# A change to a kernel

A Trainium2 kernel in raw Bass. Each change is traced through the code before it is run; then its result is given, and at the end why.

## The inputs

From the reference program:

~~~python
D_MODEL = 1024
BATCH = 1
SEQ = 256
DEPTH = 1
D_MIX = D_MODEL
ATTN_HEAD_DIM = 64
ATTN_HEADS = (D_MIX // 2) // ATTN_HEAD_DIM
ATTN_KV_HEADS = 2
ATTN_WIDTH = ATTN_HEADS * ATTN_HEAD_DIM
ATTN_KV_WIDTH = ATTN_KV_HEADS * ATTN_HEAD_DIM
WINDOW = 128
BLOCK = 128
ROPE_THETA = 10000.0
GLA_HEADS = 4
GLA_WIDTH = D_MIX - ATTN_WIDTH
GLA_DV = GLA_WIDTH // GLA_HEADS
GLA_DK = GLA_DV // 2
GLA_QK_WIDTH = GLA_HEADS * GLA_DK
GLA_GATE_RANK = 16
GLA_GATE_TAU = 16.0
GLA_CHUNK = 64
D_FF = 2816
PLE_DIM = 256
EPS = 1e-6
IN_SIZES = (ATTN_WIDTH, ATTN_KV_WIDTH, ATTN_KV_WIDTH,
            GLA_QK_WIDTH, GLA_QK_WIDTH, GLA_WIDTH, GLA_GATE_RANK, GLA_WIDTH)
D_IN = sum(IN_SIZES)
DEPTH_2 = 2
N_AB_LAYERS = (DEPTH_2 + 1) // 2
N_C_LAYERS = DEPTH_2 // 2
M_HEADS = 4
M_QK_DIM = 64
M_V_DIM = 128
M_CHUNK = 64
GATE_SOFTCAP = 15.0
G_HEADS = 4
G_K_DIM = 128
G_V_DIM = 128
G_CHUNK = 64
SHORT_CONV = 4
C_HEADS = 8
C_K_DIM = D_MODEL // C_HEADS
C_V_DIM = D_MODEL // C_HEADS
C_CHUNK = 32
def setup_inputs(seed=0):
    out = dict(first_inputs(seed))
    for name, value in second_inputs(seed + 1).items():
        if name != "x":
            out[name + "_2"] = value
    return out
def setup_inputs(seed=0):
    import zlib
    import numpy as np
    out = dict(_drawn_inputs(seed))
    spreads = {}
    factors = {'q_norm': 6.104,
     'k_norm': 5.215,
     'attn_sinks': 31.34,
     'ple_gate_norm': 3.801,
     'ffn_conv_b_2': 2.739}
    for name, (base, spread) in spreads.items():
        noise = np.random.default_rng([zlib.crc32(name.encode()), seed]).standard_normal(out[name].shape)
        drawn = base * np.exp(spread * noise) if base else spread * noise
        out[name] = __import__('jax').numpy.asarray(drawn.astype(out[name].dtype))
    for name, factor in factors.items():
        out[name] = (out[name] * factor).astype(out[name].dtype)
    return out
~~~

## The kernel

This version passes the check below. Parts that the changes do not touch are left out, as marked.

~~~python
from contextlib import ExitStack
import numpy as np
import concourse.bass as bass
from concourse import mybir
F32 = mybir.dt.float32
F32R = mybir.dt.float32r
U32 = mybir.dt.uint32
ALU = mybir.AluOpType
ACT = mybir.ActivationFunctionType
AX_X = mybir.AxisListType.X
P = 128
SEQ = 256
NT = SEQ // P
D = 1024
KC = D // P
# ... lines 16 to 19 left out
BANK = 512
# ... lines 21 to 62 left out
    def after(self, name):
        if self.numbered is None:
            return self.sem("pe_done"), 1
        s, n = self.numbered[name]
        return self.sem(s), n
def build(nc, A, out, numbered, stop=None):
    const_at, _ = shape_constants()
    ctx = ExitStack()
    with ctx:
        steps = Steps(nc, ctx, numbered)
        after = steps.after
        def sb(name, shape, dt=F32):
            return ctx.enter_context(nc.sbuf_tensor(name, shape, dt))
        def sem(name):
            return ctx.enter_context(nc.semaphore(name))
# ... lines 78 to 80 left out
        xh = sb("xh", [P, KC, SEQ], F32R)
        xl = sb("xl", [P, KC, SEQ], F32R)
# ... lines 83 to 87 left out
        small = sb("small", [P, 1792])
        zero_r = sb("zero_r", [P, P], F32R)
        arena = sb("arena", [P, 13824])
        psum = ctx.enter_context(nc.psum_tensor("psum", [P, 8, BANK], F32))
# ... lines 92 to 100 left out
        def bank(b, a=0, n=BANK):
            return psum[:, b, a:a + n]
# ... lines 103 to 108 left out
        nrm = arena[:, 11776:13824].rearrange("p (t d) -> p t d", t=NT)
# ... lines 110 to 114 left out
        lo_done = sem("lo_done")
        used = sem("used")
# ... lines 117 to 141 left out
        def pool_gain(pool, name):
# ... lines 143 to 146 left out
            for v in GAINS[n][1]:
                pool.dma_start(gain[:, n % 2, at:at + v.shape[0]], v.partition_broadcast(P)).then_inc(gains_in[n % 2], 16)
# ... lines 149 to 161 left out
        first_slot, total_slots = {}, 0
        for part, slots in PARTS:
            first_slot[part] = total_slots
            total_slots += slots
        def sp_slot(sp, s, i, shape, parts):
            if not (isinstance(i, int) and s + RING * i < RING):
                sp.wait_ge(lo_done, 2 * (s - RING) + 2 + 2 * RING * i)
# ... lines 169 to 198 left out
        def split_hi(act, p, shape=(4, 512), i=0):
            if p % 2 == 0:
                act.wait_ge(loaded[(p // 2) % RING], 32 * (p // 2 // RING + 1) + 32 * i)
            if not (isinstance(i, int) and p + 2 * RING * i < RING):
                act.wait_ge(used, p - RING + 1 + 2 * RING * i)
            r, hi, _ = piece_of(p, shape)
            nc.scalar.activation(hi, r, ACT.Copy).then_inc(hi_done, 1)
        def split_lo(dve, p, shape=(4, 512), i=0):
            dve.wait_ge(hi_done, p + 1 + 2 * RING * i)
            r, hi, lo = piece_of(p, shape)
            nc.vector.tensor_tensor(lo, r, hi.bitcast(F32), ALU.subtract).then_inc(lo_done, 1)
        def weights(p, a, b):
            return (whi[:, p % RING, 0:a * b].rearrange("p (a b) -> p a b", a=a),
                    wlo[:, p % RING, 0:a * b].rearrange("p (a b) -> p a b", a=a))
        def three(pe_out, sh, sl, mh, ml, start, stop):
            nc.tensor.matmul(pe_out, sh, mh, start=start, stop=False, skip_group_check=True)
            nc.tensor.matmul(pe_out, sh, ml, start=False, stop=False, skip_group_check=True)
            return nc.tensor.matmul(pe_out, sl, mh, start=False, stop=stop, skip_group_check=True)
        def pe_turn(pe, X, t, b, to, tile, ready):
            pe.wait_ge(*after(ready))
            for c in range(4):
                last = nc.tensor.transpose(bank(to, c * P, P), tile[:, t, b * BANK + c * P:b * BANK + c * P + P], ident)
            last.then_inc(*steps.did("pe", f"{X}.T{t}{b}"))
        def turned(t, b, at):
            return (bank(at).rearrange("p (c t) -> p c t", c=4),
                    xh[:, 4 * b:4 * b + 4, t * P:t * P + P], xl[:, 4 * b:4 * b + 4, t * P:t * P + P])
        def act_turn(act, X, t, b, at):
            src, hi, _ = turned(t, b, at)
            act.wait_ge(*after(f"{X}.T{t}{b}"))
            nc.scalar.activation(hi, src, ACT.Copy).then_inc(*steps.did("act", f"{X}.xh{t}{b}"))
        def dve_turn(dve, X, t, b, at):
            src, hi, lo = turned(t, b, at)
            dve.wait_ge(*after(f"{X}.xh{t}{b}"))
            nc.vector.tensor_tensor(lo, src, hi.bitcast(F32), ALU.subtract).then_inc(*steps.did("dve", f"{X}.xl{t}{b}"))
        half_power = few.take(64)
        junk, junk2 = few.take(1), few.take(1)
        def pool_rstd(pool, name, total, n, count, scratch):
            nc.gpsimd.tensor_scalar(scratch, total, 1.0 / count, EPS, ALU.mult, ALU.add)\
                .then_inc(*steps.did("pool", f"{name}.mean"))
            pool.wait_ge(*after(f"{name}.mean"))
# ... lines 239 to 241 left out
        POST = {"abo": "abp", "ffn2": "ffn2p", "hgo": "hgp", "ffn3": "ffn3p"}
        BANKS = [(t, b) for t in range(NT) for b in range(2)]
        sums = {}
        def row_sums(X):
            if X not in sums:
                sums[X] = (few.take(4), few.take(NT), few.take(NT))
            return sums[X]
        def cut(tile, t, b):
            return tile[:, t, b * BANK:b * BANK + BANK]
        def product_ready(prev, t, b):
            if (t, b) == (1, 1):
                return used, 2 * (first_slot[prev] + dict(PARTS)[prev])
            return after(f"{prev}.acc{t}{b}")
        def act_squares(act, src, total, t, b, done):
# ... lines 256 to 270 stand in the diff
                for b in range(2):
                    wait_h(act, prev, t, b)
                    act_squares(act, cut(h, t, b), total, t, b, f"{X}.ss{t}{b}")
            def scale(t, b):
                act.wait_ge(*after(f"{X}.r{t}"))
                act.wait_ge(*after(f"{X}.w{t}{b}"))
# ... lines 277 to 287 stand in the diff
                act_turn(act, X, 1, b, 2 + b)
        def wait_h(eng, prev, t, b):
            if prev == "x":
                if b == 0:
                    eng.wait_ge(x_in[t], 16)
# ... lines 293 to 303 stand in the diff
                        .then_inc(*steps.did("pool", f"{Y_}.{ss}m{t}"))
                    pool.wait_ge(*after(f"{Y_}.{ss}{t}1"))
                    pool.wait_ge(*after(f"{Y_}.{ss}m{t}"))
                    nc.gpsimd.tensor_scalar(m, total[:, 2 * t + 1:2 * t + 2], 1.0 / D, m, ALU.mult, ALU.add)\
                        .then_inc(*steps.did("pool", f"{Y_}.{ss}n{t}"))
                    pool.wait_ge(*after(f"{Y_}.{ss}n{t}"))
                    nc.gpsimd.tensor_tensor(r[:, t:t + 1], m, half_power[:, 0:1], ALU.pow)\
                        .then_inc(*steps.did("pool", f"{Y_}.{'pr' if ss == 'ps' else 'r'}{t}"))
        def dve_between(dve, prev, X):
            def product_gain(t, b):
                g = gain_of(dve, POST[prev])
                dve.wait_ge(*after(f"{prev}.ps{t}{b}"))
                nc.vector.tensor_tensor(cut(nrm, t, b), bank(2 * t + b), g[:, b * BANK:b * BANK + BANK], ALU.mult)\
                    .then_inc(*steps.did("dve", f"{prev}.p{t}{b}"))
            def gated(t, b):
                dve.wait_ge(*after(f"ple.g{t}{b}"))
                nc.vector.tensor_tensor(cut(sgm, t, b), cut(sgm, t, b), cut(emb, t, b), ALU.mult).then_inc(*steps.did("dve", f"ple.m{t}{b}"))
# ... lines 321 to 326 left out
            def add(t):
                for b in range(2):
# ... lines 329 to 336 left out
                    elif prev == "ple":
                        dve.wait_ge(*after(f"ple.m{t}{b}"))
# ... lines 339 to 342 left out
            def gained(t, b):
                g = gain_of(dve, X)
                dve.wait_ge(*after(f"{X}.ss{t}{b}"))
# ... lines 346 to 353 left out
            if prev == "x":
# ... lines 355 to 358 left out
                for t, b in BANKS:
                    dve_turn(dve, X, t, b, 2 * t + b)
                return
            if prev in POST or prev == "ple":
                prepare(1)
# ... lines 364 to 387 stand in the diff
                for n, (hi, lo) in enumerate(parts):
                    if (t, b) == (0, 0):
                        pe.wait_ge(lo_done, p + n + 1)
                    wh, wl = weights(p + n, 1, D)
                    last = three(bank(2 * t + b), hi[:, tok], lo[:, tok], wh[:, 0, col], wl[:, 0, col],
                                 start=(start and n == 0), stop=(n == len(parts) - 1))
                    if (t, b) == (1, 1):
# ... lines 395 to 436 stand in the diff
                    kc = 2 * k + kk
# ... lines 438 to 447 stand in the diff
                pe_piece(pe, p + c, hidh[:, q, c, :], hidl[:, q, c, :], False, i)
        def ffn_loop(eng, body):
            body(0)
            with eng.Fori(1, GROUPS // 2) as i:
# ... lines 452 to 460 stand in the diff
                for half in range(2):
                    q = p + 4 + 6 * half
                    pe_gate_up(pe, n, i * 2 + half + 1, (half + 1) % 2, q, i)
# ... lines 464 to 470 left out
        def act_hidden(act, n, g, q, p, i):
            G0 = n * GROUPS
            first = isinstance(g, int) and g == 0
            act.wait_ge(used, p + 2 * RING * i - (0 if first else 2))
            if n < 2:
                nc.scalar.activation(sg[:, q], psum[:, 4 + 2 * q:6 + 2 * q, 0:256], ACT.Silu).then_inc(sg_ready, 1)
# ... lines 477 to 508 left out
        def act_hid_hi(act, n, g, q, p, i):
            act.wait_ge(hp_ready, g + n * GROUPS + 1)
            if not (isinstance(g, int) and g < 2):
                act.wait_ge(used, p - 6 + 2 * RING * i)
# ... lines 513 to 539 left out
        def dve_ffn(dve, n, following):
# ... lines 541 to 557 left out
            first_pieces(split_lo, dve, following, (0, 1))
            dve_hid_lo(dve, n, g, 0)
            if n == 1:
                dve_turn_p(dve)
            first_pieces(split_lo, dve, following, (2, 3))
        def rows(a):
            return a.rearrange("p (b n) -> p b n", b=2)
        def first_pieces(split, eng, st, which):
            for k in which if st in stages else ():
                if st in ("ple", "ab"):
                    first, shape = (2 * first_slot["emb"], (2, D)) if st == "ple" else (2 * first_slot["ab"], (8, 16))
                    split(eng, first + k, shape if k < 2 else (4, 512) if st == "ab" else (2, D))
                else:
                    split(eng, 2 * first_slot[st] + k)
        ALL = slice(None)
# ... lines 573 to 606 left out
        def piece_at(part, u):
            return 2 * (first_slot[part] + 2 * u)
# ... lines 609 to 616 left out
        eT = arena[:, 0:3072].rearrange("p (s k n) -> p s k n", s=3, k=8)
        a_ss, a_r = few.take(20), few.take(20)
# ... lines 619 to 628 stand in the diff
            pe_unit(pe, piece_at(X, 2), columns=[(0, bank(5, 0, 256), True), (128, bank(5, 256, 256), False)],
                    rows=[(256, 272, [bank(6, 0, 16), bank(6, 16, 16)], (True, False))], shape=(4, 272))
        def act_a_rows(act):
            act.wait_ge(used, piece_at("mix0", 2))
            sq = sqa.rearrange("p (t n) -> p t n", t=NT)
            nc.scalar.activation(sq[:, :, 0:512], psum[:, 0:2, :], ACT.Square).then_inc(*steps.did("act", "a.sq"))
            nc.scalar.activation(sq[:, :, 512:640], psum[:, 2:4, 0:128], ACT.Square).then_inc(*steps.did("act", "a.sk"))
            nc.scalar.activation(av, psum[:, 2:4, 128:256], ACT.Copy).then_inc(*steps.did("act", "a.v"))
        def pool_a(pool):
            pool.wait_ge(*after("a.ss"))
            pool_rstd(pool, "a.r", a_ss, 20, 64, a_r)
        def dve_a_sums(dve):
            sq = sqa.rearrange("p (t n) -> p t n", t=NT)
            ss = a_ss.rearrange("p (t k) -> p t k", t=NT)
            dve.wait_ge(*after("a.sk"))
            nc.vector.tensor_reduce(ss, sq.rearrange("p t (k d) -> p t k d", d=64), AX_X, ALU.add)\
                .then_inc(*steps.did("dve", "a.ss"))
        def dve_a_rows(dve):
# ... lines 647 to 663 left out
            for name, n, out_, heads in (("k", kn, kr, 2), ("q", qn, qr, 8)):
# ... lines 665 to 668 left out
                lo, hi = slice(0, 32), slice(32, 64)
                dve.wait_ge(*after(f"a.{name}g"))
                nc.vector.tensor_tensor(o[:, :, :, lo], v[:, :, :, lo], c, ALU.mult).then_inc(*steps.did("dve", f"a.{name}1"))
                nc.vector.tensor_tensor(o[:, :, :, hi], v[:, :, :, hi], c, ALU.mult).then_inc(*steps.did("dve", f"a.{name}2"))
                if name == "q":
                    dve.wait_ge(*after("a.kr"))
                nc.vector.tensor_tensor(t_, v[:, :, :, hi], s, ALU.mult).then_inc(*steps.did("dve", f"a.{name}3"))
                dve.wait_ge(*after(f"a.{name}3"))
                nc.vector.tensor_tensor(o[:, :, :, lo], o[:, :, :, lo], t_, ALU.subtract).then_inc(*steps.did("dve", f"a.{name}4"))
                dve.wait_ge(*after(f"a.{name}4"))
                nc.vector.tensor_tensor(t_, v[:, :, :, lo], s, ALU.mult).then_inc(*steps.did("dve", f"a.{name}5"))
                dve.wait_ge(*after(f"a.{name}5"))
                nc.vector.tensor_tensor(o[:, :, :, hi], o[:, :, :, hi], t_, ALU.add).then_inc(*steps.did("dve", f"a.{name}r"))
# ... lines 682 to 697 left out
        def act_a_turned(act):
            act.wait_ge(*after("a.T"))
            nc.scalar.activation(rows(qT), psum[:, 0:2, :], ACT.Copy).then_inc(*steps.did("act", "a.qT"))
# ... lines 701 to 704 left out
        def pe_a_scores(pe):
            for name in ("a.qT", "a.kT", "g.q", "g.k", "g.glr"):
                pe.wait_ge(*after(name))
            for par in range(2):
                part = slice(64 * par, 64 * par + 64)
# ... lines 710 to 852 left out
        def dve_g_sum(dve):
# ... lines 854 to 856 left out
            for c in range(2):
                part = slice(c * 256, c * 256 + 256)
# ... lines 859 to 872 left out
        def dve_level_l(dve, X, n, half, q, k, e, l, ready=()):
# ... lines 874 to 887 left out
        def pe_g_levels(pe):
            for t in range(NT):
                pe_turn(pe, "mix0o", t, 0, t, mix, "a.mix1")
            for n in range(len(ALL_LEVELS) + 1):
# ... lines 892 to 902 left out
                for par in range(2):
                    part = slice(64 * par, 64 * par + 64)
                    for c in range(2):
# ... lines 906 to 909 left out
                        for t in range(NT):
                            tok = slice(c * 256 + t * P, c * 256 + t * P + P)
# ... lines 912 to 916 left out
        def dve_g_put(dve, n):
            dve.wait_ge(*after(f"g.P{n}"))
            if n == 0:
                nc.vector.tensor_copy(g_cross, psum[:, 4:6, 0:256]).then_inc(*steps.did("dve", "g.put0"))
# ... lines 921 to 931 left out
        def dve_g_levels(dve):
            for n, half in enumerate(ALL_LEVELS):
                ready = ["g.b", "g.q"] if n == 0 else [f"g.l{n - 1}"]
# ... lines 935 to 953 left out
        def act_g_gate(act):
            act.wait_ge(used, piece_at("mix0o", 0))
# ... lines 956 to 975 left out
        def dve_g_out(dve):
# ... lines 977 to 987 left out
            for t in range(NT):
                nc.vector.tensor_tensor(mix[:, t, 512:1024], osq[:, t * 512:t * 512 + 512], sil[:, t, :], ALU.mult)\
                    .then_inc(*steps.did("dve", f"mix0o.n{t}"))
# ... lines 991 to 1021 left out
        def act_mix0(act):
# ... lines 1023 to 1039 left out
            out_splits(split_hi, act, "mix0o", (4, 5))
            act_heads(act, "g", psum[:, 4:6, :], osq.rearrange("p (t n) -> p t n", t=NT), "g.O")
            out_splits(split_hi, act, "mix0o", (6,))
# ... lines 1043 to 1049 stand in the diff
            dve_params(dve)
            split4(split_lo, dve, M(1), which=(2, 3))
            split4(split_lo, dve, M(2), (4, 272))
            dve_a_sums(dve)
            split4(split_lo, dve, M(3), which=(0, 1))
# ... lines 1055 to 1067 left out
            out_splits(split_lo, dve, "mix0o", (4, 5))
            dve_g_out(dve)
# ... lines 1070 to 1076 stand in the diff
                    last = nc.tensor.transpose(bank(6, c * 256 + t * P, P), p_rows[:, t, c * P:c * P + P], ident)
            last.then_inc(*steps.did("pe", "emb.T"))
        def act_turn_p(act):
            act.wait_ge(*after("emb.T"))
            act.wait_ge(used, 2 * (first_slot["emb"] - 1))
            nc.scalar.activation(hidh[:, 1], bank(6).rearrange("p (c t) -> p c t", c=2), ACT.Copy).then_inc(*steps.did("act", "emb.xh"))
        def dve_turn_p(dve):
            dve.wait_ge(*after("emb.xh"))
            nc.vector.tensor_tensor(hidl[:, 1], bank(6).rearrange("p (c t) -> p c t", c=2), hidh[:, 1].bitcast(F32), ALU.subtract)\
                .then_inc(*steps.did("dve", "emb.xl"))
        def pe_ple(pe):
            pe.wait_ge(*after("emb.xl"))
            p = 2 * first_slot["emb"]
            for c in range(2):
                pe.wait_ge(lo_done, p + c + 1)
                wh, wl = weights(p + c, 1, D)
                for t, b in BANKS:
                    tok, col = slice(t * P, t * P + P), slice(b * BANK, b * BANK + BANK)
# ... lines 1095 to 1104 stand in the diff
        def act_ple(act):
            total = emb_sums[0]
            act.wait_ge(used, 2 * first_slot["ple"])
            for t in range(NT):
                nc.scalar.activation(rows(sgm[:, t, :]), made(t), ACT.Square, accum_out=total[:, t:t + 1])\
# ... lines 1110 to 1116 stand in the diff
            for t in range(NT):
                pool.wait_ge(*after(f"emb.ss{t}"))
                pool_rstd(pool, f"emb.r{t}", total[:, t:t + 1], 1, D, r[:, t:t + 1])
        def dve_ple(dve):
            _, r = emb_sums
            g = gain_of(dve, "emb")
            out_splits(split_lo, dve, "ple", (2, 3))
            for t in range(NT):
                dve.wait_ge(*after(f"emb.r{t}"))
# ... lines 1126 to 1132 stand in the diff
        Y = {"dk": arena[:, 0:1024], "dq": arena[:, 1024:2048], "dv": arena[:, 2048:3072], "mqk": arena[:, 8192:9216]}
        krow, qrow, vb = arena[:, 3072:4096], arena[:, 4096:5120], arena[:, 5120:6144]
# ... lines 1135 to 1148 left out
        def spread_heads(a, t=None):
            return a.rearrange("p (t k) -> p t k", k=4).unsqueeze(3).broadcast_to([P, a.shape[1] // 4, 4, P])
        def conv_banks(name):
            return {"mqk": (0, 1), "dk": (0, 1), "dq": (6, 7), "dv": (0, 1)}[name]
        def conv_tap(name, k, c):
            if name == "mqk":
# ... lines 1155 to 1165 stand in the diff
            for c in range(4):
                last = nc.scalar.activation(Y[name][:, c * 256:c * 256 + 256], bank(b[c // 2], (c % 2) * 256, 256), ACT.Identity,
# ... lines 1168 to 1178 left out
                last.then_inc(*steps.did("dve", f"{name}.c{k}"))
        def act_conv_silu(act, name):
# ... lines 1181 to 1199 stand in the diff
            z, src = by_t(gz), bank(7, 0, 32).rearrange("p (t n) -> p t n", t=NT)
            b = spread["ab_m_gate_bias_2"].unsqueeze(1).broadcast_to([P, NT, 8])
# ... lines 1202 to 1233 left out
        def pe_gate_sums(pe):
# ... lines 1235 to 1250 left out
            pe.wait_ge(*after("gate.col"))
# ... lines 1252 to 1256 left out
        def dve_gate_rows(dve):
            dve.wait_ge(*after("gate.cum"))
            nc.vector.tensor_copy(gcum, bank(7, 0, 16)).then_inc(*steps.did("dve", "gate.col"))
            dve.wait_ge(*after("gate.col"))
# ... lines 1261 to 1295 left out
        def dve_m_v(dve):
            dve.wait_ge(used, ab_p["mv"] + 4)
# ... lines 1298 to 1301 left out
        def pe_m_scores(pe):
# ... lines 1303 to 1305 left out
            for par in range(2):
                part = slice(64 * par, 64 * par + 64)
# ... lines 1308 to 1347 left out
        def dve_m_norm(dve):
            dve.wait_ge(*after("m.sq"))
            nc.vector.tensor_reduce(m_ss, m_sq.rearrange("p (k d) -> p k d", d=P), AX_X, ALU.add).then_inc(*steps.did("dve", "m.ss"))
# ... lines 1351 to 1409 left out
        def dve_delta_matrices(dve):
            dve.wait_ge(*after("dE"))
            for name, b, dst in (("dNT", 2, dNT), ("dat", 4, dat)):
                dve.wait_ge(*after(f"{name}.p"))
                nc.vector.tensor_tensor(by_t(dst), psum[:, b:b + 2, :], by_t(dE), ALU.mult).then_inc(*steps.did("dve", name))
# ... lines 1415 to 1434 left out
        def act_delta_start(act):
            for name, dst, b in (("dN", dN, 0), ("dX", dX, 2)):
                act.wait_ge(*after(f"{name}.T"))
                nc.scalar.activation(by_t(dst), psum[:, b:b + 2, :], ACT.Copy).then_inc(*steps.did("act", name))
# ... lines 1439 to 1503 left out
        def dve_delta_out(dve):
# ... lines 1505 to 1528 left out
            nc.vector.tensor_reduce(d_ss, d_sq.rearrange("p (k d) -> p k d", d=P), AX_X, ALU.add).then_inc(*steps.did("dve", "d.ss"))
# ... lines 1530 to 1534 left out
            dve.wait_ge(*after("ab.last"))
            for t in range(NT):
                nc.vector.tensor_tensor(mix[:, t, 512:1024], mix[:, t, 512:1024], gtmp[:, t * 512:t * 512 + 512], ALU.mult)\
                    .then_inc(*steps.did("dve", f"abo.n{t}"))
        def pe_ab(pe):
# ... lines 1540 to 1548 left out
            pe.wait_ge(*after("dq.c0"))
# ... lines 1550 to 1569 left out
        def pe_turn_after(pe):
            for k in range(4):
                if k == 0:
                    pe.wait_ge(*after("d.o1"))
                pe_out(pe, "abo", k)
            for t in range(NT):
                pe_turn(pe, "abo", t, 1, 6 + t, mix, f"abo.n{t}")
# ... lines 1577 to 1585 stand in the diff
            S("dk", (0,))
            act_conv_silu(act, "mqk")
# ... lines 1588 to 1606 left out
            act.wait_ge(*after("m.ss"))
            act.wait_ge(*after("m.n"))
            act.wait_ge(used, ab_p["mo"] + 4)
            act.wait_ge(*after("dk.ss"))
            nc.scalar.activation(by_t(arena[:, 9216:10240]), psum[:, 6:8, :], ACT.Sigmoid).then_inc(*steps.did("act", "m.sig"))
            nc.scalar.activation(dE, dE0, ACT.Copy).then_inc(*steps.did("act", "dE"))
            S("dg", (0, 1, 2))
            for name, dst, b in (("kT2", kT2, 4), ("kbT", kbT, 2), ("qT2", qT2, 6)):
                act.wait_ge(*after(f"{name}.T"))
                nc.scalar.activation(rows(dst), psum[:, b:b + 2, :], ACT.Copy).then_inc(*steps.did("act", name))
# ... lines 1617 to 1619 left out
            act.wait_ge(used, ab_p["dg"] + 4)
            act.wait_ge(*after("dat"))
            nc.scalar.activation(by_t(gtmp), psum[:, 6:8, :], ACT.Silu).then_inc(*steps.did("act", "d.gate"))
# ... lines 1623 to 1627 left out
            nc.scalar.activation(by_t(d_sq), mix[:, :, 512:1024], ACT.Square).then_inc(*steps.did("act", "d.osq"))
            out_splits(split_hi, act, "abo", (5,))
# ... lines 1630 to 1642 stand in the diff
            dve_m_v(dve)
            dve_gate_rows(dve)
# ... lines 1645 to 1677 left out
            for n in range(len(SOLVE)):
                dve_delta_level(dve, n)
                if n in (3, 4):
                    out_splits(split_lo, dve, "abo", (n - 3,))
            for t in range(NT):
                dve_turn(dve, "abo", t, 0, 6 + t)
            dve_delta_out(dve)
# ... lines 1685 to 1691 stand in the diff
            pool_delta(pool)
            next_gain(pool, gains)
        HW = 4 * SEQ
# ... lines 1695 to 1703 left out
        hu = lambda n: piece_at("hg", n)
# ... lines 1705 to 1726 left out
        def act_h_forget(act, u):
            act.wait_ge(used, hu(u) + 4)
# ... lines 1729 to 1755 left out
        def act_h_q(act, u):
            act.wait_ge(used, hu(2 + u) + 4)
            nc.scalar.activation(hq[u], wide2(4 + 2 * u), ACT.Silu).then_inc(*steps.did("act", f"hq{u}"))
        def act_h_v(act, u):
            act.wait_ge(used, hu(4 + u) + 4)
            act.wait_ge(*after("hg.T11"))
            nc.scalar.activation(mix[:, :, 512 * u:512 * u + 512], psum[:, 4 + 2 * u:6 + 2 * u, :], ACT.Copy, scale=float(P) ** -0.5)\
                .then_inc(*steps.did("act", f"hv{u}"))
        def act_h_gate(act, u):
            act.wait_ge(used, hu(6 + u) + 4)
# ... lines 1766 to 1773 stand in the diff
            X = f"h{u}"
            if n >= 2:
                pe.wait_ge(*after(f"{X}.put{n - 2}"))
            elif u == 1:
# ... lines 1778 to 1807 left out
        def dve_h_levels(dve, u, pieces):
            X = f"h{u}"
            for n, half in enumerate(ALL_LEVELS):
                if n == 0:
                    ready = [f"hb{u}", f"hq{u}", f"hk{u}", "hb1", "hk1"] if u == 0 else ["h0.l7", "hq1"]
                else:
                    ready = [f"{X}.l{n - 1}"]
# ... lines 1815 to 1836 left out
        def act_h_square(act, u):
            act.wait_ge(*after(f"h{u}.O"))
            nc.scalar.activation(by_t(h_sq[u]), psum[:, 6:8, :], ACT.Square).then_inc(*steps.did("act", f"ho{u}.sq"))
        def pool_h(pool, u):
            pool.wait_ge(*after(f"ho{u}.ss"))
            pool_rstd(pool, f"ho{u}.r", h_ss[u], 8, P, h_r[u])
        def dve_h_sums(dve, u):
            dve.wait_ge(*after(f"ho{u}.sq"))
            nc.vector.tensor_reduce(h_ss[u], h_sq[u].rearrange("p (k d) -> p k d", d=P), AX_X, ALU.add).then_inc(*steps.did("dve", f"ho{u}.ss"))
# ... lines 1846 to 1850 left out
        def dve_h_out_gate(dve, u):
            m = mix[:, :, 512 * u:512 * u + 512]
            dve.wait_ge(*after(f"ho{u}.n"))
# ... lines 1854 to 1862 stand in the diff
            pe.wait_ge(*after("hq0"))
            for n in range(4):
# ... lines 1865 to 1892 left out
        def act_hg(act):
# ... lines 1894 to 1925 left out
            for t in range(NT):
                act_turn(act, "hgo", t, 0, 4 + t)
            out_splits(split_hi, act, "hgo", (0, 1))
            act_h_square(act, 1)
            out_splits(split_hi, act, "hgo", (2, 3, 4, 5))
# ... lines 1931 to 1937 stand in the diff
            dve_bounds(dve)
            S(1, (1, 2, 3))
# ... lines 1940 to 1969 left out
            out_splits(split_lo, dve, "hgo", (2, 3))
            dve_h_out_norm(dve, 1)
            dve_h_out_gate(dve, 1)
            out_splits(split_lo, dve, "hgo", (4, 5))
# ... lines 1974 to 1980 stand in the diff
            pool.wait_ge(*after("h0.O"))
            nc.gpsimd.memset(h_at, 0.0).then_inc(*steps.did("pool", "h1.at0"))
            pool_h(pool, 0)
            g = gain_of(pool, "hgh")
            for u in range(2):
                a = by_t(h_sil[u])
                pool.wait_ge(*after(f"hs{u}"))
                nc.gpsimd.tensor_tensor(a, a, g[:, 512 * u:512 * u + 512].unsqueeze(1).broadcast_to([P, NT, 512]), ALU.mult)\
                    .then_inc(*steps.did("pool", "hg.last" if u else "hs0.g"))
# ... lines 1990 to 2045 left out
        STAGES = ["ffn0", "mix0", "ffn1", "ple", "ab", "ffn2", "hg", "ffn3"]
# ... lines 2047 to 2053 stand in the diff
        def _(sp):
            for st in stages:
                if st.startswith("ffn"):
# ... lines 2057 to 2069 left out
        def _(pool):
# ... lines 2071 to 2074 left out
            for prev, st in steps_of:
# ... lines 2076 to 2091 left out
                if st == "ab":
                    pool_ab(pool, gains)
                if st == "hg":
                    pool_hg(pool, gains)
# ... lines 2096 to 2106 stand in the diff
                    act_mix0(act)
                if st == "ple":
                    act_ple(act)
                if st == "ab":
                    act_ab(act)
                if st == "hg":
                    act_hg(act)
        @block.vector
# ... lines 2115 to 2125 stand in the diff
                    dve_mix0(dve)
                if st == "ple":
                    dve_ple(dve)
                if st == "ab":
# ... lines 2130 to 2165 left out
~~~

## The check

Each version is built for the chip and then run in the instruction-level simulator with its race detector on. The run must end, and the outputs must be finite and agree with the reference within bounds. A version can fail by a data race, a semaphore race, a deadlock, NaN or inf, wrong values, a read of memory that it has not written, or a refusal by the build. The simulator fills memory that was never written with NaN and refuses most reads of bytes that still belong to an earlier tile. The race detector takes semaphore waits and drains, with what follows from them, as order. Queue order serves between TensorE's matmuls and transposes, except in the row-tile case below; on another engine it does not order a compute instruction's write after an earlier compute instruction's read, whatever the distance. It also counts as data races, when nothing orders them, two engines on one PSUM bank and 32-partition quadrant, reads included; two matmuls from different row tiles of one tiling mode into one bank and quadrant; and two Pool instructions in which different Q7 cores both read or both write the same 16 partitions, the cores being counted from each operand's start partition. A wait on an engine's compute instruction covers its earlier compute instructions. Most reads of SBUF or PSUM bytes last written under another tensor's name are refused, padding included.

## Change 1, to the kernel above

~~~diff
--- before.py
+++ after.py
@@ -256,15 +256,18 @@
             nc.scalar.activation(cut(nrm, t, b), src, ACT.Square, accum_out=total[:, 2 * t + b:2 * t + b + 1])\
                 .then_inc(*steps.did("act", done))
         def act_between(act, prev, X):
-            if prev in POST:
-                for t, b in BANKS:
+            def product_squares(t, b):
+                if prev in POST:
                     act.wait_ge(*product_ready(prev, t, b))
                     act_squares(act, bank(2 * t + b), row_sums(prev)[0], t, b, f"{prev}.ps{t}{b}")
+            for t, b in BANKS[:3]:
+                product_squares(t, b)
             if prev == "ple":
                 for t, b in BANKS:
                     act.wait_ge(*product_ready(prev, t, b))
                     nc.scalar.activation(cut(sgm, t, b), bank(2 * t + b), ACT.Sigmoid).then_inc(*steps.did("act", f"ple.g{t}{b}"))
             if X is None:
+                product_squares(1, 1)
                 return
             total, _, r = row_sums(X)
             def squares(t):
@@ -277,11 +280,17 @@
                 nc.scalar.activation(cut(nrm, t, b), cut(nrm, t, b), ACT.Identity, scale=r[:, t:t + 1])\
                     .then_inc(*steps.did("act", f"{X}.n{t}{b}"))
             squares(0)
+            product_squares(1, 1)
             scale(0, 0)
             scale(0, 1)
-            squares(1)
-            act_turn(act, X, 0, 0, 0)
-            act_turn(act, X, 0, 1, 1)
+            if prev in POST:
+                act_turn(act, X, 0, 0, 0)
+                act_turn(act, X, 0, 1, 1)
+                squares(1)
+            else:
+                squares(1)
+                act_turn(act, X, 0, 0, 0)
+                act_turn(act, X, 0, 1, 1)
             for b in range(2):
                 scale(1, b)
             for b in range(2):
@@ -293,11 +302,11 @@
             else:
                 eng.wait_ge(*after(f"{prev}.h{t}{b}"))
         def pool_between(pool, prev, X):
-            for Y_, ss in ((prev, "ps"), (X, "ss")):
-                if (ss == "ps" and prev not in POST) or Y_ is None:
-                    continue
-                total, mean, r = row_sums(Y_)
-                for t in range(NT):
+            for t in range(NT):
+                for Y_, ss in ((prev, "ps"), (X, "ss")):
+                    if (ss == "ps" and prev not in POST) or Y_ is None:
+                        continue
+                    total, mean, r = row_sums(Y_)
                     m = mean[:, t:t + 1]
                     pool.wait_ge(*after(f"{Y_}.{ss}{t}0"))
                     nc.gpsimd.tensor_scalar(m, total[:, 2 * t:2 * t + 1], 1.0 / D, EPS, ALU.mult, ALU.add)\
@@ -364,24 +373,41 @@
             gained(0, 0)
             gained(0, 1)
             add(1)
+            dve_turn(dve, X, 0, 0, 0)
+            dve_turn(dve, X, 0, 1, 1)
             gained(1, 0)
             gained(1, 1)
-            dve_turn(dve, X, 0, 0, 0)
-            dve_turn(dve, X, 0, 1, 1)
             dve_turn(dve, X, 1, 0, 2)
             dve_turn(dve, X, 1, 1, 3)
-        def pe_between(pe, X):
-            for t, b in BANKS:
-                pe_turn(pe, X, t, b, 2 * t + b, nrm, f"{X}.n{t}{b}")
+        def pe_between(pe, X, piece):
+            def halves_turned(t, k):
+                if X.startswith("ffn"):
+                    if k % 2 == 0:
+                        pe.wait_ge(*after(f"{X}.xl{t}{k // 2}"))
+                elif k == 0:
+                    pe.wait_ge(*after(f"{X}.xl{t}1"))
+            for b in range(2):
+                pe_turn(pe, X, 0, b, b, nrm, f"{X}.n0{b}")
+            for k in range(4):
+                if k == 3:
+                    for b in range(2):
+                        pe_turn(pe, X, 1, b, 2 + b, nrm, f"{X}.n1{b}")
+                halves_turned(0, k)
+                piece(0, k)
+            for k in range(4):
+                halves_turned(1, k)
+                piece(1, k)
         def wait_turned(pe, X, b):
             pe.wait_ge(*after(f"{X}.xl1{b}"))
-        def pe_piece(pe, p, hi, lo, start, i=0):
+        def pe_piece(pe, p, hi, lo, start, i=0, tile=None):
             pe.wait_ge(lo_done, p + 1 + 2 * RING * i)
             wh, wl = weights(p, 1, D)
             for t, b in BANKS:
-                tok, col = slice(t * P, t * P + P), slice(b * BANK, b * BANK + BANK)
-                last = three(bank(2 * t + b), hi[:, tok], lo[:, tok], wh[:, 0, col], wl[:, 0, col], start=start, stop=False)
-            last.then_inc(used, 1)
+                if tile in (None, t):
+                    tok, col = slice(t * P, t * P + P), slice(b * BANK, b * BANK + BANK)
+                    last = three(bank(2 * t + b), hi[:, tok], lo[:, tok], wh[:, 0, col], wl[:, 0, col], start=start, stop=False)
+            if tile != 0:
+                last.then_inc(used, 1)
         def pe_last_pieces(pe, X, p, parts, start=False):
             for t, b in BANKS:
                 tok, col = slice(t * P, t * P + P), slice(b * BANK, b * BANK + BANK)
@@ -395,42 +421,43 @@
                         last.then_inc(used, 1)
                 if (t, b) != (1, 1):
                     last.then_inc(*steps.did("pe", f"{X}.acc{t}{b}"))
-        def pe_out(pe, part, k):
-            if k == 0:
+        def pe_out(pe, part, k, tile=None):
+            if k == 0 and tile is None:
                 wait_turned(pe, part, 0)
-            pe_piece(pe, 2 * first_slot[part] + k, xh[:, k, :], xl[:, k, :], k == 0)
+            pe_piece(pe, 2 * first_slot[part] + k, xh[:, k, :], xl[:, k, :], k == 0, tile=tile)
         def pe_out_last(pe, part):
             wait_turned(pe, part, 1)
-            pe_last_pieces(pe, part, 2 * first_slot[part] + 4, [(xh[:, k, :], xl[:, k, :]) for k in range(4, 8)])
-        def pe_unit(pe, p, rows=(), columns=(), shape=(4, 512), which=(0, 1, 2, 3), turned=None):
+            for k in (4, 5):
+                pe_out(pe, part, k)
+            pe_last_pieces(pe, part, 2 * first_slot[part] + 6, [(xh[:, k, :], xl[:, k, :]) for k in (6, 7)])
+        def pe_unit(pe, p, rows=(), columns=(), shape=(4, 512), which=(0, 1, 2, 3), tile=None):
             for k in which:
-                if turned and k % 2 == 0:
-                    wait_turned(pe, turned, k // 2)
                 pe.wait_ge(lo_done, p + k + 1)
                 wh, wl = weights(p + k, shape[0] // 2, shape[1])
                 for kk in range(2):
                     kc = 2 * k + kk
                     for c0, c1, outs, starts in rows:
-                        for t in range(NT):
+                        for t in range(NT) if tile is None else (tile,):
                             tok = slice(t * P, t * P + P)
                             last = three(outs[t], xh[:, kc, tok], xl[:, kc, tok], wh[:, kk, c0:c1], wl[:, kk, c0:c1],
                                          start=(kc == 0 and starts[t]), stop=(kc == KC - 1))
+                    tok = slice(0, SEQ) if tile is None else slice(tile * P, tile * P + P)
                     for c0, o, starts in columns:
-                        last = three(o, wh[:, kk, c0:c0 + P], wl[:, kk, c0:c0 + P], xh[:, kc, :], xl[:, kc, :],
-                                     start=(kc == 0 and starts), stop=(kc == KC - 1))
-                last.then_inc(used, 1)
+                        last = three(o[:, tok], wh[:, kk, c0:c0 + P], wl[:, kk, c0:c0 + P], xh[:, kc, tok], xl[:, kc, tok],
+                                     start=(kc == 0 and starts and tile != 1), stop=(kc == KC - 1))
+                if tile != 0:
+                    last.then_inc(used, 1)
         def out_splits(split, eng, part, which):
             for k in which:
                 split(eng, 2 * first_slot[part] + k, (2, D))
         def split4(fn, eng, p, shape=(4, 512), which=(0, 1, 2, 3)):
             for k in which:
                 fn(eng, p + k, shape)
-        def pe_gate_up(pe, n, g, q, p, i):
+        def pe_gate_up(pe, n, g, q, p, i, which=(0, 1, 2, 3), tile=None):
             if not isinstance(g, int) or n * GROUPS + g >= 2:
                 pe.wait_ge(hid_lo, g + n * GROUPS - 1)
-            for k in range(4):
-                if isinstance(g, int) and g == 0 and k % 2 == 0:
-                    wait_turned(pe, f"ffn{n}", k // 2)
+            a, z = (0, SEQ) if tile is None else (tile * P, tile * P + P)
+            for k in which:
                 pe.wait_ge(lo_done, p + k + 1 + 2 * RING * i)
                 wh, wl = weights(p + k, 2, 512)
                 for kk in range(2):
@@ -438,10 +465,11 @@
                     for c in range(2):
                         for j in range(2):
                             col = slice(256 * j + 128 * c, 256 * j + 128 * c + 128)
-                            last = three(psum[:, 4 + 2 * q + c, 256 * j:256 * j + 256], wh[:, kk, col],
-                                         wl[:, kk, col], xh[:, kc, :], xl[:, kc, :],
-                                         start=(kc == 0 and j == 0), stop=(kc == KC - 1))
-                last.then_inc(used, 1)
+                            last = three(psum[:, 4 + 2 * q + c, 256 * j + a:256 * j + z], wh[:, kk, col],
+                                         wl[:, kk, col], xh[:, kc, a:z], xl[:, kc, a:z],
+                                         start=(kc == 0 and j == 0 and tile != 1), stop=(kc == KC - 1))
+                if tile != 0:
+                    last.then_inc(used, 1)
         def pe_down(pe, n, g, q, p, i):
             pe.wait_ge(hid_lo, g + n * GROUPS + 1)
             for c in range(2):
@@ -452,9 +480,8 @@
                 body(i)
         def pe_ffn(pe, n):
             X = f"ffn{n}"
-            pe_between(pe, X)
             p = 2 * first_slot[X]
-            pe_gate_up(pe, n, 0, 0, p, 0)
+            pe_between(pe, X, lambda t, k: pe_gate_up(pe, n, 0, 0, p, 0, which=(k,), tile=t))
             for b in range(4):
                 nc.tensor.matmul(bank(b), zero_r[:, :], xh[:, 0:2, :], start=True, stop=True, skip_group_check=True)
             def body(i):
@@ -619,10 +646,9 @@
         a_max, a_neg, a_den, a_exs = few.take(16), few.take(16), few.take(16), few.take(16)
         def pe_a_proj(pe):
             X = "mix0"
-            pe_between(pe, X)
-            wait_turned(pe, X, 1)
+            pe_between(pe, X, lambda t, k: pe_unit(pe, piece_at(X, 0), rows=[(0, 512, [bank(0), bank(1)], (True, True))],
+                                                   which=(k,), tile=t))
             pe_params(pe)
-            pe_unit(pe, piece_at(X, 0), rows=[(0, 512, [bank(0), bank(1)], (True, True))])
             pe.wait_ge(*after("params"))
             pe_unit(pe, piece_at(X, 1), rows=[(0, 256, [bank(2, 0, 256), bank(3, 0, 256)], (True, True))],
                     columns=[(256, bank(4, 0, 256), True), (384, bank(4, 256, 256), False)])
@@ -1043,7 +1069,7 @@
             for t in range(NT):
                 act_turn(act, "mix0o", t, 1, 6 + t)
             out_splits(split_hi, act, "mix0o", (7,))
-            first_pieces(split_hi, act, "ffn1", (0, 1))
+            first_pieces(split_hi, act, "ffn1", (0, 1, 2, 3))
         def dve_mix0(dve):
             M = lambda u: piece_at("mix0", u)
             split4(split_lo, dve, M(1), which=(0, 1))
@@ -1070,7 +1096,7 @@
             for t in range(NT):
                 dve_turn(dve, "mix0o", t, 1, 6 + t)
             out_splits(split_lo, dve, "mix0o", (7,))
-            first_pieces(split_lo, dve, "ffn1", (0, 1))
+            first_pieces(split_lo, dve, "ffn1", (0, 1, 2, 3))
         def pe_turn_p(pe):
             for c in range(2):
                 for t in range(NT):
@@ -1095,10 +1121,7 @@
                     last = three(bank(4 + 2 * t + b), hidh[:, 1, c, tok], hidl[:, 1, c, tok], wh[:, 0, col], wl[:, 0, col],
                                  start=(c == 0), stop=(c == 1))
                 last.then_inc(used, 1)
-            pe_between(pe, "ple")
-            wait_turned(pe, "ple", 1)
-            for k in range(4):
-                pe_out(pe, "ple", k)
+            pe_between(pe, "ple", lambda t, k: pe_out(pe, "ple", k, tile=t))
             pe_out_last(pe, "ple")
         def made(t):
             return psum[:, 4 + 2 * t:6 + 2 * t, :]
@@ -1110,7 +1133,7 @@
                     .then_inc(*steps.did("act", f"emb.ss{t}"))
             out_splits(split_hi, act, "ple", range(2, 8))
             act.wait_ge(*after("emb.ss1"))
-            first_pieces(split_hi, act, "ab", (0, 1))
+            first_pieces(split_hi, act, "ab", (0, 1, 2, 3))
         emb_sums = few.take(NT), few.take(NT)
         def pool_ple(pool):
             total, r = emb_sums
@@ -1126,7 +1149,7 @@
                 nc.vector.scalar_tensor_tensor(rows(emb[:, t, :]), made(t), r[:, t:t + 1], rows(g), ALU.mult, ALU.mult)\
                     .then_inc(*steps.did("dve", f"emb.e{t}"))
             out_splits(split_lo, dve, "ple", (4, 5, 6, 7))
-            first_pieces(split_lo, dve, "ab", (0, 1))
+            first_pieces(split_lo, dve, "ab", (0, 1, 2, 3))
         ab_p = {"small": 2 * first_slot["ab"]}
         for n, name in enumerate(("mqk", "mv", "dk", "dq", "dv", "mo", "dg")):
             ab_p[name] = ab_p["small"] + 2 + 4 * n
@@ -1155,11 +1178,12 @@
                 return conv_m[:, k * 4 + c:k * 4 + c + 1]
             c += {"dq": 0, "dk": 4, "dv": 8}[name]
             return conv_g[:, k * 12 + c:k * 12 + c + 1]
-        def pe_conv_unit(pe, name, ready=()):
+        def pe_conv_unit(pe, name, ready=(), which=(0, 1, 2, 3), tile=None):
             for r in ready:
                 pe.wait_ge(*after(r))
             b = conv_banks(name)
-            pe_unit(pe, ab_p[name], columns=[(c * P, bank(b[c // 2], (c % 2) * 256, 256), c % 2 == 0) for c in range(4)])
+            pe_unit(pe, ab_p[name], columns=[(c * P, bank(b[c // 2], (c % 2) * 256, 256), c % 2 == 0) for c in range(4)],
+                    which=which, tile=tile)
         def act_conv_first(act, name):
             act.wait_ge(used, ab_p[name] + 4)
             b = conv_banks(name)
@@ -1181,19 +1205,22 @@
             act.wait_ge(*after(f"{name}.c0"))
             nc.scalar.activation(Y[name], Y[name], ACT.Silu).then_inc(*steps.did("act", f"{name}.y"))
         def pe_ab_first(pe):
-            pe_between(pe, "ab")
-            wait_turned(pe, "ab", 1)
-            for k in range(2):
-                pe.wait_ge(lo_done, ab_p["small"] + k + 1)
-                wh, wl = weights(ab_p["small"] + k, 4, 16)
-                for kk in range(4):
-                    kc = 4 * k + kk
-                    for t in range(NT):
-                        tok = slice(t * P, t * P + P)
-                        last = three(bank(7, t * 16, 16), xh[:, kc, tok], xl[:, kc, tok], wh[:, kk, :], wl[:, kk, :],
-                                     start=(kc == 0 and t == 0), stop=(kc == KC - 1))
-                last.then_inc(used, 1)
-            pe_conv_unit(pe, "mqk")
+            def piece(t, k):
+                if k == 0:
+                    for m in range(2):
+                        if m == 1:
+                            pe.wait_ge(*after(f"ab.xl{t}1"))
+                        pe.wait_ge(lo_done, ab_p["small"] + m + 1)
+                        wh, wl = weights(ab_p["small"] + m, 4, 16)
+                        for kk in range(4):
+                            kc = 4 * m + kk
+                            tok = slice(t * P, t * P + P)
+                            last = three(bank(7, t * 16, 16), xh[:, kc, tok], xl[:, kc, tok], wh[:, kk, :], wl[:, kk, :],
+                                         start=(kc == 0 and t == 0), stop=(kc == KC - 1))
+                        if t == 1:
+                            last.then_inc(used, 1)
+                pe_conv_unit(pe, "mqk", which=(k,), tile=t)
+            pe_between(pe, "ab", piece)
             pe_unit(pe, ab_p["mv"], rows=[(0, 512, [bank(2), bank(3)], (True, True))])
         def dve_gates(dve):
             dve.wait_ge(used, ab_p["small"] + 2)
@@ -1577,9 +1604,8 @@
             pe_out_last(pe, "abo")
         def act_ab(act):
             S = lambda name, which=(0, 1, 2, 3): split4(split_hi, act, ab_p[name], which=which)
-            S("mqk", (2,))
+            S("mqk", (2, 3))
             act_gates(act)
-            S("mqk", (3,))
             S("mv", (0, 1, 2))
             act_conv_first(act, "mqk")
             S("mv", (3,))
@@ -1630,13 +1656,12 @@
             for t in range(NT):
                 act_turn(act, "abo", t, 1, 6 + t)
             out_splits(split_hi, act, "abo", (6, 7))
-            first_pieces(split_hi, act, "ffn2", (0, 1))
+            first_pieces(split_hi, act, "ffn2", (0, 1, 2, 3))
         def dve_ab(dve):
             S = lambda name, which=(0, 1, 2, 3): split4(split_lo, dve, ab_p[name], which=which)
-            S("mqk", (2,))
+            S("mqk", (2, 3))
             dve_gates(dve)
             dve_gate_logs(dve)
-            S("mqk", (3,))
             S("mv", (0, 1, 2))
             dve_conv_rest(dve, "mqk")
             S("mv", (3,))
@@ -1685,7 +1710,7 @@
             for t in range(NT):
                 dve_turn(dve, "abo", t, 1, 6 + t)
             out_splits(split_lo, dve, "abo", (6, 7))
-            first_pieces(split_lo, dve, "ffn2", (0, 1))
+            first_pieces(split_lo, dve, "ffn2", (0, 1, 2, 3))
         def pool_ab(pool, gains):
             next_gain(pool, gains)
             pool_ab_masks(pool)
@@ -1766,8 +1791,9 @@
             if u == 1:
                 act.wait_ge(*after("h0.P8"))
             nc.scalar.activation(by_t(h_sil[u]), psum[:, 4:6, :], ACT.Silu).then_inc(*steps.did("act", f"hs{u}"))
-        def pe_h_columns(pe, n, b):
-            pe_unit(pe, hu(n), columns=[(c * P, bank(b + c // 2, (c % 2) * 256, 256), c % 2 == 0) for c in range(4)])
+        def pe_h_columns(pe, n, b, which=(0, 1, 2, 3), tile=None):
+            pe_unit(pe, hu(n), columns=[(c * P, bank(b + c // 2, (c % 2) * 256, 256), c % 2 == 0) for c in range(4)],
+                    which=which, tile=tile)
         def pe_h_piece(pe, n, k, b):
             pe_unit(pe, hu(n), rows=[(0, 512, [bank(b), bank(b + 1)], (True, True))], which=(k,))
         def pe_h_level(pe, u, n):
@@ -1854,9 +1880,7 @@
             dve.wait_ge(*after("hg.last" if u else "hs0.g"))
             nc.vector.tensor_tensor(m, m, by_t(h_sil[u]), ALU.mult).then_inc(*steps.did("dve", f"hgo.m{u}"))
         def pe_hg(pe):
-            pe_between(pe, "hg")
-            wait_turned(pe, "hg", 1)
-            pe_h_columns(pe, 0, 0)
+            pe_between(pe, "hg", lambda t, k: pe_h_columns(pe, 0, 0, which=(k,), tile=t))
             pe_h_columns(pe, 1, 2)
             pe_h_columns(pe, 2, 4)
             pe_h_columns(pe, 3, 6)
@@ -1931,7 +1955,7 @@
             for t in range(NT):
                 act_turn(act, "hgo", t, 1, 4 + t)
             out_splits(split_hi, act, "hgo", (6, 7))
-            first_pieces(split_hi, act, "ffn3", (0, 1))
+            first_pieces(split_hi, act, "ffn3", (0, 1, 2, 3))
         def dve_hg(dve):
             S = lambda n, which=(0, 1, 2, 3): split4(split_lo, dve, hu(n), which=which)
             S(1, (0,))
@@ -1974,7 +1998,7 @@
             for t in range(NT):
                 dve_turn(dve, "hgo", t, 1, 4 + t)
             out_splits(split_lo, dve, "hgo", (6, 7))
-            first_pieces(split_lo, dve, "ffn3", (0, 1))
+            first_pieces(split_lo, dve, "ffn3", (0, 1, 2, 3))
         def pool_hg(pool, gains):
             pool.wait_ge(*after("hd1.ln"))
             nc.gpsimd.memset(h_at, 0.0).then_inc(*steps.did("pool", "h0.at0"))
@@ -2047,7 +2071,6 @@
         stages = STAGES[:STAGES.index(stop) + 1] if stop else STAGES
         ENDS = dict(zip(STAGES, ["ffn0", "mix0o", "ffn1", "ple", "abo", "ffn2", "hgo", "ffn3"]))
         steps_of = list(zip(["x"] + [ENDS[st] for st in stages], stages + [None]))
-        LATE = ("x", "mix0o", "ple", "abo", "hgo")
         following = dict(zip(stages, stages[1:] + [None]))
         block = ctx.enter_context(nc.Block())
         @block.sync
@@ -2096,11 +2119,9 @@
         @block.scalar
         def _(act):
             act_loads(act)
-            first_pieces(split_hi, act, "ffn0", (0, 1))
+            first_pieces(split_hi, act, "ffn0", (0, 1, 2, 3))
             for prev, st in steps_of:
                 act_between(act, prev, st)
-                if prev in LATE:
-                    first_pieces(split_hi, act, st, (2, 3))
                 if st and st.startswith("ffn"):
                     act_ffn(act, int(st[3]), following[st])
                 if st == "mix0":
@@ -2115,11 +2136,9 @@
         def _(dve):
             nc.vector.memset(zero_r[:, :].bitcast(F32), 0.0).then_inc(*steps.did("dve", "zero_r"))
             nc.vector.memset(ones, 1.0).then_inc(*steps.did("dve", "ones"))
-            first_pieces(split_lo, dve, "ffn0", (0, 1))
+            first_pieces(split_lo, dve, "ffn0", (0, 1, 2, 3))
             for prev, st in steps_of:
                 dve_between(dve, prev, st)
-                if prev in LATE:
-                    first_pieces(split_lo, dve, st, (2, 3))
                 if st and st.startswith("ffn"):
                     dve_ffn(dve, int(st[3]), following[st])
                 if st == "mix0":
~~~

### Trace

**Step 1. Hunks in order.**
- `act_between`: bank (1,1) product squares move after `squares(0)`. For `prev in POST`, tile 0 turns move before `squares(1)`. Touches nrm, banks 0 to 3, xh.
- `pool_between`: the loops swap, with t outside and ps/ss inside.
- `dve_between`: tile 0 turns now come before `gained(1, b)`.
- `pe_between`: takes a `piece` callback. It does tile 0 transposes, pieces (0,0) to (0,2), tile 1 transposes, piece (0,3), then pieces (1,0) to (1,3).
- `pe_piece`, `pe_out`, `pe_unit`, `pe_gate_up`: gain a tile argument; tile 0 leaves out the `used` increment, and tile 1 of a column unit leaves out `start`.
- `pe_out_last`: pieces 4 and 5 go through `pe_out`; 6 and 7 stay in `pe_last_pieces`.
- Callers for ffn, mix0, ple, ab and hg pass callbacks.
- `first_pieces` becomes (0,1,2,3) at the ends of mix0, ple, ab and hg, and before ffn0. The `LATE` calls go.
- `act_ab`/`dve_ab`: `S("mqk", (2, 3))` moves before the gates.

**Step 2. Moved product squares.** Does ACT's `squares(0)`, which waits for h0b, block `ps11` in a cycle? DVE's `prepare(1)` presumably needs ps11 through `product_gain`. The printed order is `prepare(1)`, `gained(0, 0)`, `gained(0, 1)`, `add(1)`. `gained(0, 0)` waits for ss00, which needs h00, so add(0) must already have been issued. No line between `prepare(1)` and `gained(0, 0)` holds it, so it comes before `prepare(1)`, in the lines left out. Then add(0) gives h0, squares(0) runs, ps11 follows, and prepare(1) can go on. No cycle.

**Step 3. Pool order.** For t=0: ps00, ps01, then ss00, ss01; then t=1. pr0 is issued before anything that needs h0. pr1 comes after r0, which needs ss01 from `squares(0)` only. add(1) needs pr1; nothing in the t=0 half needs add(1). This order is consistent.

**Step 4. DVE turns early.** `dve_turn(dve, X, 0, 0, 0)` waits for xh00. In the else branch ACT issues it after `squares(1)`, which needs h1 from `add(1)`, already ahead on DVE. In the POST branch it comes even sooner. `gained(1, b)` then follows. No cycle here.

**Step 5. PSUM flags and banks.** `pe_gate_up` tile 0 writes columns 0:128 and 256:384 of banks 4 and 5, with start at kc=0, j=0. That clears the bank's bits. Tile 1 writes 128:256 and 384:512 without start; the Trainium skill's PSUM page says a clear bit means overwrite, so the first write there lands fresh and the rest add. For the mix0 rows, tile 0 goes to bank 0 and tile 1 to bank 1. Both held tile 0 transposes, which xl01 shows consumed, since `halves_turned` waits for `xl{t}1` at k=0. Tile 1 transposes go to banks 2 and 3. No conflict appears.

**Step 6. Ring size.** Each loop trip of the ffn uses 12 pieces (`q = p + 4 + 6 * half`) and adds `2 * RING * i`, so RING is 6. A split of p waits for used >= p - 5. First pieces 2 and 3 of a stage starting at p0 need used >= p0-3 and p0-2. `pe_out_last` now releases pieces 4 and 5 ahead of the final pair, giving p0-2. These early splits can proceed.

**Step 7. Which pieces must be split before `act_between` ends?** PE reaches the tile 1 transposes only after `piece(0, 0)`, `piece(0, 1)` and `piece(0, 2)`, each with a `lo_done` wait. `act_between` ends in `act_turn(act, X, 1, b, 2 + b)`, which waits for `X.T1b`. So pieces 0 to 2 of the callback must be split before or inside the between phase.
- ffn0: pieces 0 to 3 are split before the loop. Good.
- mix0: `first_pieces` goes to the else branch, `split(eng, 2 * first_slot[st] + k)`, k = 0 to 3. These are the four pieces of unit 0, and dve_ffn prints (0,1) and (2,3). Good.
- ffn1: split at the end of mix0, all four. Good.

**Step 8. ple.** Here `first_pieces` starts at `2 * first_slot["emb"]`, with k = 0 to 3. emb takes two pieces (`for c in range(2)` in `pe_ple`), so k = 2 and 3 are ple pieces 0 and 1. ple pieces 2 to 7 are split by `out_splits(split_hi, act, "ple", range(2, 8))` in `act_ple` and by `out_splits(split_lo, dve, "ple", (2, 3))` and `out_splits(split_lo, dve, "ple", (4, 5, 6, 7))` in `dve_ple`. Do those run before PE needs them?

With L = 2 * first_slot["ple"], the callback is `pe_out(pe, "ple", k, tile=t)`, whose `pe_piece` does `pe.wait_ge(lo_done, p + 1 + 2 * RING * i)` with p = L + k.
- k=0: lo_done >= L+1, met by first pieces.
- k=1: lo_done >= L+2, met.
- k=2: lo_done >= L+3. Only the split of L+2 raises it so far.

In the scalar block, `act_between(act, prev, st)` is issued, then `act_ple(act)`. The split of L+2 therefore stands behind `act_turn(act, "ple", 1, 0, 2)`, which waits for `ple.T10`. DVE is the same: its `dve_turn(dve, X, 1, 0, 2)` waits for ple.xh10, before `dve_ple`.

`ple.T10` is posted by `pe_turn(pe, X, 1, b, 2 + b, ...)`, issued under `if k == 3`, after `piece(0, 2)`. PE sits at the lo_done wait for L+3, ACT at ple.T10, and neither can move. This is a closed cycle of PE, ACT and DVE, independent of timing. Before the change PE did all four transposes first, so the cycle is new.

**Step 9. Can anything else raise lo_done to L+3?** In the printed code only `split_lo` increments it, and it waits for `hi_done` p+1 for the same piece. No printed call reaches L+2 before `act_ple`. The tail of dve_ffn splits only k up to 3, that is L+1.

**Step 10. ab and hg.** ab repeats the fault: small+4 (mqk piece 2) is needed at `piece(0, 2)`, while `S("mqk", (2, 3))` stands in `act_ab` after the between phase. Its first pieces reach only small+3. hg has four first pieces of unit 0 and would be fine.

**Step 11. Weighing.** The stages ffn0, mix0 and ffn1 trace clean in the printed lines: disjoint tile columns of xh/xl, transposes gated by n1b. Left-out lines could hide a race there, but nothing printed points to one. The ple cycle is certain on every schedule and is the first stop. The forecast is a deadlock in the ple stage.

Verdict before the run: it deadlocks (chance of passing: 3 in 100).

### Result

The version deadlocked.

~~~text
DeadlockException: Deadlock detected!
simulate(): machine quiescent with 52 timeline(s) still parked — deadlock:
  core 0 I-1566: parked on SemWait { wait: SyncWait { sync_type: semaphore, id: 126, ant_name: Some("pe_done"), wait_mode: sem_ge_imm, wait_value: Some(51), wait_reg: None }, receive_overhead_ns: 8 }
  core 0 I-3261: parked on SemWait { wait: SyncWait { sync_type: semaphore, id: 125, ant_name: Some("act_done"), wait_mode: sem_ge_imm, wait_value: Some(94), wait_reg: None }, receive_overhead_ns: 7 }
  core 0 I-335: parked on SemWait { wait: SyncWait { sync_type: semaphore, id: 107, ant_name: Some("lo_done"), wait_mode: sem_ge_imm, wait_value: Some(166), wait_reg: None }, receive_overhead_ns: 0 }
  core 0 I-7083: parked on SemWait { wait: SyncWait { sync_type: semaphore, id: 107, ant_name: Some("lo_done"), wait_mode: sem_ge_imm, wait_value: Some(165), wait_reg: None }, receive_overhead_ns: 29 }
[cut]
~~~

## Trying a fix

Steps 8 and 10 found it: `lo_done` 165 is PE at L+3, L = 162; `pe_done` 51 and `act_done` 94 are ACT and DVE in their tile 1 turns. The third piece of `ple` and `ab` must be split before those turns.

~~~diff
--- before.py
+++ after.py
@@ -1132,5 +1132,5 @@
                 nc.scalar.activation(rows(sgm[:, t, :]), made(t), ACT.Square, accum_out=total[:, t:t + 1])\
                     .then_inc(*steps.did("act", f"emb.ss{t}"))
-            out_splits(split_hi, act, "ple", range(2, 8))
+            out_splits(split_hi, act, "ple", range(3, 8))
             act.wait_ge(*after("emb.ss1"))
             first_pieces(split_hi, act, "ab", (0, 1, 2, 3))
@@ -1144,5 +1144,5 @@
             _, r = emb_sums
             g = gain_of(dve, "emb")
-            out_splits(split_lo, dve, "ple", (2, 3))
+            out_splits(split_lo, dve, "ple", (3,))
             for t in range(NT):
                 dve.wait_ge(*after(f"emb.r{t}"))
@@ -1605,5 +1605,5 @@
         def act_ab(act):
             S = lambda name, which=(0, 1, 2, 3): split4(split_hi, act, ab_p[name], which=which)
-            S("mqk", (2, 3))
+            S("mqk", (3,))
             act_gates(act)
             S("mv", (0, 1, 2))
@@ -1660,5 +1660,5 @@
         def dve_ab(dve):
             S = lambda name, which=(0, 1, 2, 3): split4(split_lo, dve, ab_p[name], which=which)
-            S("mqk", (2, 3))
+            S("mqk", (3,))
             dve_gates(dve)
             dve_gate_logs(dve)
@@ -2122,4 +2122,6 @@
             first_pieces(split_hi, act, "ffn0", (0, 1, 2, 3))
             for prev, st in steps_of:
+                if st in ("ple", "ab"):
+                    first_pieces(split_hi, act, st, (4,))
                 act_between(act, prev, st)
                 if st and st.startswith("ffn"):
@@ -2139,4 +2141,6 @@
             first_pieces(split_lo, dve, "ffn0", (0, 1, 2, 3))
             for prev, st in steps_of:
+                if st in ("ple", "ab"):
+                    first_pieces(split_lo, dve, st, (4,))
                 dve_between(dve, prev, st)
                 if st and st.startswith("ffn"):
~~~

Piece k = 4 is L+2 in `ple` and mqk piece 2 in `ab`, with the right shapes. Its split waits for `used` to reach L-3 or small-1, which the previous stage's PE work supplies without the between phase. Piece 3 is needed only after the tile 1 transposes, so it may stay behind. In `ab` six pieces fill the ring of six exactly. The later stages have not yet run, and left-out lines could hide a race there. Chance of passing: 80 in 100.

The patched version passed the check.

The failing run shows the cycle in `ple`, and the pass bears out the mend in `ple` and `ab`; the two pairs of moved splits were not tested apart, and the patched version was not run on a chip. The patch cures the fault but gives up an overlap: in `ab` the split waits for `used` at small-1, raised only in bank (1,1), so the sigmoids of the three earlier banks wait too. For `ab`, "third piece" means mqk piece 2. For `ple`, that `used` reaches L-3 without the between phase rests on the end of `pe_ffn`, which is left out.

## Why change 1 failed

The rule: on queues that run in order, the work that feeds a wait must not stand behind something that the waiting engine supplies only after that wait, directly or through another engine. It follows from the order of the waits in the printed code.

Before the change, `pe_between` issued all four transposes ahead of any product that reads the turned rows, so the later splits could stand behind the turns. A chip would hang too: the Trainium skill's page on debugging hangs names unsatisfiable semaphore waits as a cause, and the code orders these on every schedule.

The trace in hindsight. The trace's forecast was right. Step 8 decided it, and step 9 closed it: no other split reaches that piece. Step 2 rests on left-out lines: the place of `add(0)` and what `prepare(1)` does. The `ab` cycle of step 10 is real in the code, since mqk piece 2 is small+4 while the first pieces end at small+3. The failing run stopped at `ple` before it; the patched version mends both. Step 10's clearance of hg and the flag argument of step 5 concern lines that the patched version leaves alone, and it passes.

To carry over. When a product is moved ahead of a transpose on PE, list each piece it waits for and check that ACT and DVE split that piece before their own waits on that transpose. Count from where the first-pieces list really starts, here emb or the small unit.
